# A change to a kernel

A Trainium2 kernel in raw Bass for eight cores. Each change is traced through the code before it is run; then its result is given, and at the end why.

## The inputs

From the reference program:

~~~python
D_MODEL = 1024
BATCH = 8
SEQ = 2048
DEPTH = 4
DEC_BATCH = 128
DEC_SEQ = 1
PAST_LEN = 16384
PAGE_SIZE = 128
CONV_WIDTH = D_MODEL // 2
CONV_HEADS = 8
CONV_K = 3
SSM_WIDTH = D_MODEL // 2
SSM_GROUP = 16
SSM_GROUPS = SSM_WIDTH // SSM_GROUP
SSM_STATE = 64
_FF_RAW = (8 * D_MODEL + 2) // 3
D_FF = ((_FF_RAW + 255) // 256) * 256
N_IN = 3 * CONV_WIDTH + SSM_WIDTH + 2 * D_MODEL
RMS_EPS = 1e-6
DT_MIN = 1e-3
DT_MAX = 1e-1
kernel_name = "gated_conv_s5_hybrid_step"
def setup_inputs(seed: int = 0) -> dict:
    key = jax.random.key(seed)
    ks = jax.random.split(key, 32)
    f32 = jnp.float32
    nrm = lambda k, s, sc: jax.random.normal(k, s, f32) * sc
    lam_im_base = jnp.pi * jnp.arange(SSM_STATE, dtype=f32)
    return {
        "x_prompt": nrm(ks[0], (BATCH, SEQ, D_MODEL), 1.0),
        "x_sample": nrm(ks[1], (DEC_BATCH, DEC_SEQ, D_MODEL), 1.0),
        "state_conv": nrm(ks[2], (DEPTH, DEC_BATCH, CONV_K - 1, CONV_WIDTH), 1.0),
        "state_ssm_re": nrm(ks[3], (DEPTH, DEC_BATCH, SSM_GROUPS, SSM_STATE), 0.5),
        "state_ssm_im": nrm(ks[4], (DEPTH, DEC_BATCH, SSM_GROUPS, SSM_STATE), 0.5),
        "norm1_g": 1.0 + nrm(ks[5], (DEPTH, D_MODEL), 0.02),
        "w_in": nrm(ks[6], (DEPTH, D_MODEL, N_IN), D_MODEL ** -0.5),
        "conv_w": nrm(ks[7], (DEPTH, CONV_K, CONV_WIDTH), CONV_K ** -0.5),
        "conv_b": nrm(ks[8], (DEPTH, CONV_WIDTH), 0.01),
        "ssm_lam_re": -0.5 + nrm(ks[9], (DEPTH, SSM_GROUPS, SSM_STATE), 0.01),
        "ssm_lam_im": lam_im_base + nrm(ks[10], (DEPTH, SSM_GROUPS, SSM_STATE), 0.01),
        "ssm_log_dt": jax.random.uniform(ks[11], (DEPTH, SSM_GROUPS), f32,
                                         math.log(DT_MIN), math.log(DT_MAX)),
        "ssm_b_re": nrm(ks[12], (DEPTH, SSM_GROUPS, SSM_STATE, SSM_GROUP), (2 * SSM_GROUP) ** -0.5),
        "ssm_b_im": nrm(ks[13], (DEPTH, SSM_GROUPS, SSM_STATE, SSM_GROUP), (2 * SSM_GROUP) ** -0.5),
        "ssm_c_re": nrm(ks[14], (DEPTH, SSM_GROUPS, SSM_GROUP, SSM_STATE), SSM_STATE ** -0.5),
        "ssm_c_im": nrm(ks[15], (DEPTH, SSM_GROUPS, SSM_GROUP, SSM_STATE), SSM_STATE ** -0.5),
        "ssm_d": nrm(ks[16], (DEPTH, SSM_WIDTH), 1.0),
        "w_glu": nrm(ks[17], (DEPTH, SSM_WIDTH, SSM_WIDTH), SSM_WIDTH ** -0.5),
        "b_glu": nrm(ks[18], (DEPTH, SSM_WIDTH), 0.01),
        "w_branch": nrm(ks[19], (DEPTH, CONV_WIDTH + SSM_WIDTH, D_MODEL), (D_MODEL // 2) ** -0.5),
        "w_out": nrm(ks[20], (DEPTH, D_MODEL, D_MODEL), (2 * DEPTH * D_MODEL) ** -0.5),
        "norm2_g": 1.0 + nrm(ks[21], (DEPTH, D_MODEL), 0.02),
        "w_gate_up": nrm(ks[22], (DEPTH, D_MODEL, 2 * D_FF), D_MODEL ** -0.5),
        "w_down": nrm(ks[23], (DEPTH, D_FF, D_MODEL), (2 * DEPTH * D_FF) ** -0.5),
        "final_g": 1.0 + nrm(ks[24], (D_MODEL,), 0.02),
    }
~~~

## The kernel

This version passes the check below. Parts that the changes do not touch are left out, as marked.

~~~python
import math
from contextlib import ExitStack
import numpy as np
import concourse.bass as bass
import concourse.mybir as mybir
from concourse.bass_utils import run_bass_kernel_spmd
F32 = mybir.dt.float32
BF16 = mybir.dt.bfloat16
ALU = mybir.AluOpType
AF = mybir.ActivationFunctionType
D = 1024
DEPTH = 4
NS = 16
CW = 512
DFF = 2816
T = 8
NCOL = 1040
EPS = 1e-6
PI = math.pi
SAMPLE_HALF = 1
PTB = {"n1": 0, "n2": 32, "fg": 64, "cw": 72, "cb": 120, "d": 136, "bg": 152}
NPT = 168
FFN_PASSES = ((0, 12), (12, 10))
PRE = {2: 3, 3: 2}
def unit_table(npj=1):
    u = []
    def win(tag, *c):
        u.append((tag, "w_in", 0, 8, list(c)))
# ... lines 29 to 50 left out
UNITS = unit_table()
ULEN = [kt * sum(n for _, n in cols) for (_, _, _, kt, cols) in UNITS]
UOFF = [sum(ULEN[:i]) for i in range(len(ULEN))]
WLEN = sum(ULEN)
class Op:
    __slots__ = ("eng", "fns", "deps", "needed", "val", "sem", "mode", "cost", "prio", "pos", "nbytes", "tab")
TABLE = {"Ln": 1, "Exp": 1, "Gelu": 2, "Sigmoid": 3, "Silu": 4, "Sin": 5}
class Sched:
    ENGS = ("pe", "act", "dve", "pool", "sp")
    def __init__(self):
        self.ops = []
        self.prog = {e: [] for e in self.ENGS}
        self.last_w = {}
        self.readers = {}
        self.last_dma = {}
        self.bias = 0
        self.cur = None
    def group(self):
        self.cur = "open"
    def endgroup(self):
        self.cur = None
    def op(self, eng, fn, reads=(), writes=(), deps=(), dma_sem=None, mode=None, cost=100.0, nbytes=0, tab=0, bias=0):
        d = list(deps)
        for k in reads:
            w = self.last_w.get(k)
            if w is not None:
                d.append(w)
        for k in writes:
            w = self.last_w.get(k)
            if w is not None:
                d.append(w)
            d.extend(self.readers.get(k, ()))
        if dma_sem is not None and dma_sem in self.last_dma:
            d.append(self.last_dma[dma_sem])
        if eng == "pe" and isinstance(self.cur, Op):
            o = self.cur
            assert o.mode == mode
            o.fns.append(fn)
            o.cost += cost
        else:
            o = Op()
            o.eng, o.fns, o.needed, o.val, o.sem = eng, [fn], False, None, dma_sem
            o.mode, o.cost, o.prio, o.nbytes, o.tab = mode, cost, len(self.ops) + self.bias + bias, nbytes, tab
            o.deps = {}
            o.pos = len(self.ops)
            self.ops.append(o)
            if eng == "pe" and self.cur == "open":
                self.cur = o
        for x in d:
            if x is not o:
                o.deps[x.pos] = x
        if dma_sem is not None:
            self.last_dma[dma_sem] = o
        for k in reads:
            self.readers.setdefault(k, []).append(o)
        for k in writes:
            self.last_w[k] = o
            self.readers[k] = []
        return o
    def users(self, keys):
        return [x for k in keys for x in self.readers.get(k, ())]
# ... lines 112 to 208 left out
    def runner(self, e, sems, dsems):
        def body(eng):
            for o in self.prog[e]:
                for x in o.deps:
                    eng.wait_ge(dsems[x.sem] if x.sem is not None else sems[x.eng], x.val)
                for fn in o.fns:
                    ins = fn(eng)
                if o.sem is not None:
                    ins.then_inc(dsems[o.sem], 16)
                elif o.needed:
                    ins.then_inc(sems[e], 1)
        return body
def heapq_push(h, x):
    h.append(x)
    i = len(h) - 1
    while i:
        p = (i - 1) >> 1
        if h[p] <= h[i]:
            break
        h[p], h[i] = h[i], h[p]
        i = p
# ... lines 230 to 246 left out
def build():
    nc = bass.Bass("TRN2", target_bir_lowering=False, dynamic_dma_scratch_size=4096)
    def din(name, shape):
        return nc.dram_tensor(name, list(shape), F32, kind="ExternalInput").ap()
    def dout(name, shape):
        return nc.dram_tensor(name, list(shape), F32, kind="ExternalOutput").ap()
# ... lines 253 to 268 left out
    chd = nc.dram_tensor("chd", [4, 4, 8, 4, 64], F32, kind="Internal").ap()
    es = ExitStack()
    def sb(name, shape, dt=F32):
        return es.enter_context(nc.sbuf_tensor(name, list(shape), dt))
    NSLOT = 6
    X = sb("X", [128, 8, NCOL])
    H = sb("H", [128, 8, NCOL], BF16)
    R = sb("R", [128, 16, NCOL], BF16)
    RING = sb("RING", [128, NSLOT, 2048], BF16)
    NSCR = 10
    SW = 520
    SCR = sb("SCR", [128, NSCR, SW])
    CIN = sb("CIN", [128, 256 + NCOL])
    TW = sb("TW", [128, 2, 16, 128])
    GS = sb("GS", [128, 2, 4, 128])
    HBF = sb("HBF", [128, 2, 2, 4, 129], BF16)
    WBF = sb("WBF", [128, 8, 2, 4, 128], BF16)
    CAF = sb("CAF", [128, 2, 9, 16, 32], BF16)
    KF = sb("KF", [128, 4, 8, 128], BF16)
    BXB = sb("BXB", [128, 2, 16, 32], BF16)
    PRS = sb("PRS", [128, 5, 512])
    AB = sb("AB", [128, 7, 64])
    HC = sb("HC", [128, DEPTH, 2, 16])
    HCR = sb("HCR", [128, 2, 4])
    CONVST = sb("CONVST", [128, DEPTH, 2, 4])
    PT = sb("PT", [128, NPT])
    IDF = sb("IDF", [128, 128])
    ONESB = sb("ONESB", [128, 128], BF16)
    MG2 = sb("MG2", [128, 2])
    EPSC = sb("EPSC", [128, 3])
    SST = sb("SST", [128, 2, 16, NS])
    SSTB = sb("SSTB", [128, 2, 16, NS], BF16)
    SNEW = sb("SNEW", [128, 2, 16, NS])
    SCV = sb("SCV", [128, 2, 4, NS])
    CINS = sb("CINS", [128, 4, NS])
    PS = es.enter_context(nc.psum_tensor("ps", [128, 8, 512], F32))
    NLD = 8
    NST = 8
    sems = {e: es.enter_context(nc.semaphore(f"s_{e}")) for e in Sched.ENGS}
    dsem_names = [f"w{i}" for i in range(NSLOT)] + [f"ld{i}" for i in range(NLD)] + [f"st{i}" for i in range(NST)]
    dsems = {k: es.enter_context(nc.semaphore(f"d_{k}")) for k in dsem_names}
    S = Sched()
    st = {"bank": 0, "nb": 6, "banks": list(range(7)), "scr": 0, "ld": 0, "st": 0}
    def bank():
        lst = st["banks"]
        st["bank"] = (st["bank"] + 1) % len(lst)
        return lst[st["bank"]]
    def scr(n=1):
        i = st["scr"]
        if i + n > NSCR:
            i = 0
        st["scr"] = (i + n) % NSCR
        return i
    def sk(i, n=1):
        return [("scr", i + t) for t in range(n)]
    def pk(*i):
        return [("prs", t) for t in i]
    def groups(c0, n):
        return range(c0 // 128, (c0 + n - 1) // 128 + 1)
    def gk(name, t, c0, n):
        return [(name, t, g) for g in groups(c0, n)]
    def numel(ap):
        m_ = 1
        for x_ in ap.shape[1:]:
            m_ *= x_
        return m_
    def load(out_ap, in_ap, writes, reads=(), deps=()):
        i = st["ld"]
        st["ld"] = (i + 1) % NLD
        return S.op("sp", lambda e: e.dma_start(out=out_ap, in_=in_ap), reads=reads, writes=writes, dma_sem=f"ld{i}",
                    deps=deps, cost=60.0, nbytes=512 * numel(out_ap))
    def store(out_ap, in_ap, reads, writes=()):
        i = st["st"]
        st["st"] = (i + 1) % NST
        return S.op("sp", lambda e: e.dma_start(out=out_ap, in_=in_ap), reads=reads, writes=writes, dma_sem=f"st{i}",
                    cost=60.0, nbytes=512 * numel(in_ap))
    def pmode(lhsT):
        def r_(v):
            return 32 if v <= 32 else (64 if v <= 64 else 128)
        return (r_(lhsT.shape[0]), r_(numel(lhsT)), str(lhsT.dtype))
    def mm(out, lhsT, rhs, start, stop, reads, writes, tag=0, bias=0, **kw):
        n = numel(rhs)
        cost = max(26.0, n * 0.23) if "tile_position" in kw else max(36.0, n / 2.4 + 1.0)
        return S.op("pe", lambda e: e.matmul(out, lhsT=lhsT, rhs=rhs, start=start, stop=stop, **kw),
                    reads=reads, writes=writes, mode=pmode(lhsT) + (tag,), cost=cost, bias=bias)
    def act(out, in_, func, reads, writes, bias_=0, **kw):
        return S.op("act", lambda e: e.activation(out=out, in_=in_, func=func, **kw), reads=reads, writes=writes,
                    cost=180.0 + 0.83 * numel(out), tab=TABLE.get(func.name, 0), bias=bias_)
    def vop(fn, out, reads, writes, bias=0, per=1.04):
        return S.op("dve", fn, reads=reads, writes=writes, cost=155.0 + per * numel(out), bias=bias)
    def tt(out, a, b, op, reads, writes, bias=0):
        return vop(lambda e: e.tensor_tensor(out=out, in0=a, in1=b, op=op), out, reads, writes, bias)
    def ts(out, a, s1, s2, op0, op1, reads, writes):
        return vop(lambda e: e.tensor_scalar(out=out, in0=a, scalar1=s1, scalar2=s2, op0=op0, op1=op1), out, reads, writes)
    def stt(out, a, s, b, op0, op1, reads, writes, bias=0):
        return vop(lambda e: e.scalar_tensor_tensor(out=out, in0=a, scalar=s, in1=b, op0=op0, op1=op1), out, reads, writes,
                   bias, 1.1)
    def cp(out, a, reads, writes):
        return vop(lambda e: e.tensor_copy(out, a), out, reads, writes)
    def bc(ap, dims, off=0):
        return bass.AP(ap.tensor, ap.offset + off, [list(ap.ap[0])] + [list(x) for x in dims])
    def pcol(name, idx):
        r = PTB[name] + idx
        return PT[:, r:r + 1]
    EVICT = -1000000
    LATER = 20000
    def blocks(half):
        if half == SAMPLE_HALF:
            return [(0, 384), (384, 384), (768, 256 + NS)]
        return [(0, 512), (512, 512)]
# ... lines 379 to 381 left out
    def issue_unit(deps=()):
        i = ust["issued"]
        if i >= len(seq):
            return
        _, l, ui = seq[i]
        slot = i % NSLOT
        o, n = UOFF[ui], ULEN[ui]
        S.op("pool", lambda e: e.dma_start(out=RING[:, slot, 0:n], in_=wseq[l, :, o:o + n]),
             writes=[("w", slot)], deps=deps, dma_sem=f"w{slot}", cost=600.0, nbytes=512 * n)
        ust["issued"] = i + 1
    class WU:
        pass
    def next_unit(tag):
        i = ust["next"]
        ui = seq[i][2]
        assert UNITS[ui][0] == tag, (tag, UNITS[ui])
        ust["next"] = i + 1
        w = WU()
        w.n = i
        w.slot = i % NSLOT
        w.kt = UNITS[ui][3]
        w.key = ("w", w.slot)
        w.v = RING[:, w.slot, 0:ULEN[ui]].rearrange("p (k c) -> p k c", k=w.kt)
        return w
    def done_unit(*ws):
        for w in ws:
            over.add(w.n)
        while ust["done"] in over:
            over.discard(ust["done"])
            ust["done"] += 1
            issue_unit()
    def memset(ap, v, writes):
        S.op("pool", lambda e: e.memset(ap, v), writes=writes, cost=100.0 + numel(ap))
    load(AB[:, 4:7, :], lam_in[:, :, :], ["AB"])
# ... lines 416 to 433 left out
        kk = pk(0, 1, 2)
# ... lines 435 to 437 left out
        dt, a, th, e1, x1, x2, c0, s0, c1, s1, den, nr, u1, u2 = (col(z) for z in range(3, 17))
# ... lines 439 to 443 left out
        act(s0, th, AF.Sin, kk, kk, scale=1.0 / 16.0)
# ... lines 445 to 488 left out
    def prep_g(l):
# ... lines 490 to 492 left out
        P = PRS[:, 3, :].rearrange("p (z x) -> p z x", z=2)
        Q = PRS[:, 4, :].rearrange("p (z x) -> p z x", z=2)
# ... lines 495 to 500 left out
        def swap(t):
            return bass.AP(t.tensor, t.offset + 256, [list(t.ap[0]), [-256, 2], [1, 256]])
        def cmul(dst, kd, src, ks, mr, mi, km):
            tt(P, src, mr, ALU.mult, ks + km + ["FFN0"], kP)
            yield
            tt(Q, swap(src), mi, ALU.mult, ks + km, kQ)
            yield
            tt(dst[:, 0, :], P[:, 0, :], Q[:, 0, :], ALU.subtract, kP + kQ, kd)
            yield
            tt(dst[:, 1, :], P[:, 1, :], Q[:, 1, :], ALU.add, kP + kQ, kd)
            yield
# ... lines 512 to 554 left out
        def v4(t):
            return t.rearrange("p z (q c) -> p z q c", q=16)
        def cmul_s(dst, kd, src, ks, zr, zi, conj=False):
            tt(v4(P), v4(src), cmr(zr), ALU.mult, ks + ["AB", "FFN0"], kP)
            yield
            sw = bass.AP(src.tensor, src.offset + 256, [list(src.ap[0]), [-256, 2], [16, 16], [1, 16]])
            tt(v4(Q), sw, cmr(zi), ALU.mult, ks + ["AB"], kQ)
            yield
            tt(dst[:, 0, :], P[:, 0, :], Q[:, 0, :], ALU.add if conj else ALU.subtract, kP + kQ, kd)
            yield
            tt(dst[:, 1, :], P[:, 1, :], Q[:, 1, :], ALU.subtract if conj else ALU.add, kP + kQ, kd)
            yield
        yield from cmul_s(w[cu], kW[cu], stb, kB, 2, 3)
        for g2 in range(2):
            h = slice(64 * g2, 64 * g2 + 64)
            act(BXB[h, :, :, 16 * g2:16 * g2 + 16], v4(w[cu])[h], AF.Copy, kW[cu], ["BXB"])
            yield
        ts(stc[:, 1, :], stc[:, 1, :], -1.0, None, ALU.mult, ALU.bypass, kC + ["FFN0"], kC)
        yield
        src, ks = stc, kC
        for m in range(9):
            for g2 in range(2):
                h = slice(64 * g2, 64 * g2 + 64)
                act(CAF[h, :, m, :, 16 * g2:16 * g2 + 16], v4(src)[h], AF.Copy, ks, ["CAF"])
                yield
            if m < 8:
                cu = 1 - cu
                yield from cmul_s(w[cu], kW[cu], src, ks, 0, 1, conj=True)
                src, ks = w[cu], kW[cu]
        yield "kernels"
        for f in range(4):
            b = 2 + f % 2 if PF["first"] else 7
            S.group()
            for ri in range(2):
                for rg in range(4):
                    q = 4 * f + rg
                    mm(PS[32 * rg:32 * rg + 32, b, 0:256], BXB[:, ri, q, :], CAF[:, ri, 0:8, q, :], ri == 0, ri == 1,
                       ["BXB", "CAF"], [("ps", b)], 0, EVICT, tile_position=(0, 32 * rg))
            S.endgroup()
            yield
            for rg in range(4):
                h = slice(32 * rg, 32 * rg + 32)
                act(KF[h, f, :, 32 * rg:32 * rg + 32], PS[h, b, 0:256].rearrange("p (t c) -> p t c", t=8), AF.Copy,
                    [("ps", b)], [("KF", f)], EVICT)
                yield
            stt(KF[:, f, 0, :], IDF[:], pcol("d", l * 4 + f), KF[:, f, 0, :], ALU.mult, ALU.add, ["IDF", "PT", ("KF", f)], [("KF", f)])
            yield
    def sample_loads(l):
        load(SST[:], sst_in[l], ["SST"])
        load(SCV[:], scv_in[l], ["SCV"])
        act(SSTB[:], SST[:], AF.Copy, ["SST"], ["SSTB"])
        store(sconv_o[l, :, 0], SCV[:, 1], ["SCV"])
    def proj(w, mt, src, name, c0, n, kts=None, b=None):
        if b is None:
            b = bank()
        kts = [(k, k) for k in range(w.kt)] if kts is None else kts
        S.group()
        for i, (kw, ks) in enumerate(kts):
            mm(PS[:, b, 0:n], w.v[:, kw, mt * 128:(mt + 1) * 128], src[:, ks, c0:c0 + n], i == 0, i == len(kts) - 1,
               [w.key] + gk(name, ks, c0, n), [("ps", b)])
        S.endgroup()
        return b
    def proj_by_row(outs, c0, n, bs=None):
        bs = [bank() for _ in outs] if bs is None else bs
        for k in range(8):
            S.group()
            for (w, mt), b in zip(outs, bs):
                mm(PS[:, b, 0:n], w.v[:, k, mt * 128:(mt + 1) * 128], H[:, k, c0:c0 + n], k == 0, k == 7,
                   [w.key] + gk("H", k, c0, n), [("ps", b)])
            S.endgroup()
        return bs
    def norm_block(gname, gidx0, out_h, c0, n, half=None):
        st["nb"] = 13 - st["nb"]
        act(EPSC[:, 2:3], EPSC[:, 0:1], AF.Ln, ["EPSC"] + gk("X", 0, c0, n), ["EPSD"])
        b = st["nb"]
        for kt in range(8):
            act(H[:, kt, c0:c0 + n], X[:, kt, c0:c0 + n], AF.Square, gk("X", kt, c0, n), gk("H", kt, c0, n))
            mm(PS[:, b, 0:n], ONESB[:], H[:, kt, c0:c0 + n], kt == 0, kt == 7, gk("H", kt, c0, n) + ["ONESB"], [("ps", b)], 0, EVICT)
        i = scr()
        act(SCR[:, i, 0:n], PS[:, b, 0:n], AF.Ln, [("ps", b), "EPSC"], sk(i), bias=EPSC[:, 0:1], scale=1.0 / D)
        act(SCR[:, i, 0:n], SCR[:, i, 0:n], AF.Exp, sk(i), sk(i), scale=-0.5)
        for kt in range(8):
            xv = X[:, kt, c0:c0 + n]
            if out_h:
                stt(H[:, kt, c0:c0 + n], xv, pcol(gname, gidx0 + kt), SCR[:, i, 0:n], ALU.mult, ALU.mult,
                    gk("X", kt, c0, n) + ["PT"] + sk(i), gk("H", kt, c0, n))
                continue
            if kt == 0:
                st["scr"] = (i + 1) % NSCR
            o = scr()
            if o == i:
                o = scr()
            stt(SCR[:, o, 0:n], xv, pcol(gname, gidx0 + kt), SCR[:, i, 0:n], ALU.mult, ALU.mult,
                gk("X", kt, c0, n) + ["PT"] + sk(i), sk(o))
            n0 = min(n, 1024 - c0)
            if n0 > 0:
                store(yp[half, :, kt, c0:c0 + n0], SCR[:, o, 0:n0], sk(o))
            if n0 < n:
                store(ysm[:, kt, :], SCR[:, o, max(n0, 0):n], sk(o))
            if half == 0:
                load(X[:, kt, c0:c0 + n], xp[1, :, kt, c0:c0 + n], gk("X", kt, c0, n))
    YA, YS, UT = 0, 4, 8
    MT = [4, 5, 6, 7, 12, 13, 14, 15]
    PF = {"g": None, "first": True}
    def pf_step(n=1):
        g = PF["g"]
        if g is None:
            return
        S.bias = 0 if PF["first"] else LATER
        for _ in range(n):
            try:
                if next(g) == "kernels" and PF["first"]:
                    return True
            except StopIteration:
                PF["g"] = None
                break
        S.bias = 0
    def pf_finish():
        while PF["g"] is not None:
            if pf_step(64):
                break
    SEQ_LH = [(h_, l_) for h_ in range(2) for l_ in range(DEPTH)]
    def add_x(j, c0, n, b):
        tt(X[:, j, c0:c0 + n], X[:, j, c0:c0 + n], PS[:, b, 0:n], ALU.add, gk("X", j, c0, n) + [("ps", b)], gk("X", j, c0, n), EVICT)
    def mixer(half, l):
        blks = blocks(half)
        has_s = half == SAMPLE_HALF
        st["banks"] = [4, 5, 6, 7]
        w0_, w1_ = next_unit("zu"), next_unit("zu")
        for bi, (c0, n) in enumerate(blks):
            bs = proj_by_row([(w0_, 0), (w0_, 1), (w1_, 0), (w1_, 1)], c0, n, [4 * (bi % 2) + z for z in range(4)])
            for f, b in enumerate(bs):
                act(R[:, UT + f, c0:c0 + n], PS[:, b, 0:n], AF.Copy, [("ps", b)], gk("R", UT + f, c0, n))
        done_unit(w0_, w1_)
        def stage_b(f):
            for hf in range(2):
                S.group()
                for s in range(T):
                    m = T - 1 - s
                    for ri in range(2):
                        for rg in (hf, hf + 2):
                            h = slice(32 * rg, 32 * rg + 32)
                            c = 256 * (rg % 2) + 128 * ri
                            mm(PS[:, rg // 2, c:c + 128], WBF[h, m, ri, f, :], R[h, UT + f, s * 128:(s + 1) * 128],
                               hf == 0 and s == 0 and ri == 0, s == T - 1, ["WBF", ("R", UT + f, s)], [("ps", rg // 2)],
                               tag=hf, tile_position=(32 * rg, 0), skip_group_check=True)
                S.endgroup()
        def scan(f):
            hb = f % 2
            gsk, hbk, hck = ["GS"], [("HBF", hb)], [("HC", l, f)]
            qs = slice(4 * f, 4 * f + 4)
            v1 = PRS[:, 0:2, :].rearrange("p r (q k) -> p r q k", q=4)
            v2 = PRS[:, 2:4, :].rearrange("p r (q k) -> p r q k", q=4)
            k1, k2 = pk(0, 1), pk(2, 3)
            p0 = PS[:, 0, 0:1]
            psg = bass.AP(p0.tensor, p0.offset, [list(p0.ap[0]), [128, 2], [256, 4], [1, 128]])
            psx = bass.AP(p0.tensor, p0.offset + 128, [list(p0.ap[0]), [-128, 2], [256, 4], [1, 128]])
            pb = [("ps", 0), ("ps", 1)]
            Cb = bc(TW[:, 0, qs, :], [[0, 2], [128, 4], [1, 128]])
            Sb = bc(TW[:, 1, qs, :], [[0, 2], [128, 4], [1, 128]])
            g = GS
            tt(v1, psg, Cb, ALU.mult, pb + ["TW"], k1)
            tt(v2, psx, Sb, ALU.mult, pb + ["TW"], k2)
            tt(g[:, 0], v1[:, 0], v2[:, 0], ALU.add, k1 + k2, [("GS", 0)])
            tt(g[:, 1], v1[:, 1], v2[:, 1], ALU.subtract, k1 + k2, [("GS", 1)])
            rt = R[:, 12 + hb, 0:1024].bitcast(F32)
            rt4 = rt.rearrange("p (q k) -> p q k", q=4)
            kr = gk("R", 12 + hb, 0, NCOL)
            r8 = AB[:, 6, 16 * l + 4 * f:16 * l + 4 * f + 4]
            act(rt4[:, :, 1:128], bc(r8, [[1, 4], [0, 127]]), AF.Copy, ["AB"], kr)
            act(rt4[:, :, 0:1], bc(r8, [[1, 4], [1, 1]]), AF.Copy, ["AB"], kr, scale=0.0)
            if half:
                act(HBF[:, hb, :, :, 0:1], HC[:, l, :, qs].rearrange("p r (q o) -> p r q o", o=1), AF.Copy, hck, hbk)
                tt(HCR[:, :, :], HC[:, l, :, qs], bc(r8, [[0, 2], [1, 4]]), ALU.mult, hck + ["AB"], ["HCR"])
                g1 = g[:, :, :, 0]
                tt(g1, g1, HCR[:, :, :], ALU.add, ["HCR", ("GS", 0), ("GS", 1)], [("GS", 0), ("GS", 1)])
            for ri in range(2):
                vop(lambda e, ri=ri: e.tensor_tensor_scan(
                    out=g[:, ri].rearrange("p q k -> p (q k)"), data0=rt, data1=g[:, ri].rearrange("p q k -> p (q k)"),
                    initial=HC[:, l, ri, 4 * f:4 * f + 1], op0=ALU.mult, op1=ALU.add),
                    g[:, ri], [("GS", ri)] + kr + hck, [("GS", ri, q) for q in range(4)], 0, 2.3)
            gk_ = [("GS", ri) for ri in range(2)] + [("GS", ri, q) for ri in range(2) for q in range(4)]
            g0 = GS[:, 0, 0, 0:1]
            gx = bass.AP(g0.tensor, g0.offset + 512, [list(g0.ap[0]), [-512, 2], [128, 4], [1, 128]])
            tt(v1, g[:, :, :, :], Cb, ALU.mult, gk_ + ["TW"], k1)
            tt(v2, gx, Sb, ALU.mult, gk_ + ["TW"], k2 + gk_)
            tt(HBF[:, hb, 0, :, 1:129], v1[:, 0], v2[:, 0], ALU.subtract, k1 + k2, hbk)
            tt(HBF[:, hb, 1, :, 1:129], v1[:, 1], v2[:, 1], ALU.add, k1 + k2, hbk)
            o1 = lambda t: t[:, :, 127]
            tt(HC[:, l, 0, qs], o1(v1[:, 0]), o1(v2[:, 0]), ALU.subtract, k1 + k2, hck)
            tt(HC[:, l, 1, qs], o1(v1[:, 1]), o1(v2[:, 1]), ALU.add, k1 + k2, hck)
        def conv_proj(w, f):
            for bi, (c0, n) in enumerate(blks):
                early = f == 0 and bi == 0 and len(blks) == 2
                bv = proj(w, 1, H, "H", c0, n, b=3 if early else None)
                bc_ = proj(w, 0, H, "H", c0, n, b=2 if early else None)
                iv = scr()
                act(SCR[:, iv, 0:n], PS[:, bv, 0:n], AF.Copy, [("ps", bv)], sk(iv))
                tt(CIN[:, 256 + c0:256 + c0 + n], PS[:, bc_, 0:n], SCR[:, iv, 0:n], ALU.mult, [("ps", bc_)] + sk(iv), ["CIN"], EVICT)
        def conv_rest(wb_, f):
            w0, w1, w2, cb = pcol("cw", l * 12 + f), pcol("cw", l * 12 + 4 + f), pcol("cw", l * 12 + 8 + f), pcol("cb", l * 4 + f)
            ia = scr(2)
            acc = bass.AP(SCR[:].tensor, SCR[:, ia, :].offset, [list(SCR[:].ap[0]), [1, NCOL]])
            ka = sk(ia, 2)
            ncol = 1040 if has_s else 1024
            row = lambda a: CIN[:, 128 * a:128 * a + 256].rearrange("p (r k) -> p r k", r=2)
            kc = [("CONVST", l, f)]
            act(acc[:, 0:ncol], CIN[:, 256:256 + ncol], AF.Identity, ["CIN", "PT"], ka, scale=w2, bias=cb)
            act(row(0)[:, :, 1:128], row(8)[:, :, 0:127], AF.Copy, ["CIN"], ["CINW"])
            if half:
                act(row(0)[:, :, 0:1], CONVST[:, l, :, f:f + 1], AF.Copy, kc, ["CINW"])
            act(CONVST[:, l, :, f:f + 1], row(8)[:, :, 127:128], AF.Copy, ["CIN"], kc)
            rd = ["CIN", "CINW", "PT"] + ka
            stt(acc[:, 0:1024], CIN[:, 128:1152], w1, acc[:, 0:1024], ALU.mult, ALU.add, rd, ka)
            stt(acc[:, 0:1024], CIN[:, 0:1024], w0, acc[:, 0:1024], ALU.mult, ALU.add, rd, ka)
            if has_s:
                sa = acc[:, 1024:1040]
                act(CINS[:, f, :], CIN[:, 1280:1296], AF.Copy, ["CIN"], ["CINS"])
                stt(sa, SCV[:, 1, f, :], w1, sa, ALU.mult, ALU.add, ["SCV", "PT"] + ka, ka)
                stt(sa, SCV[:, 0, f, :], w0, sa, ALU.mult, ALU.add, ["SCV", "PT"] + ka, ka)
            for (c0, n) in blks:
                b = proj(wb_, f % 2, H, "H", c0, n)
                tt(R[:, YA + f, c0:c0 + n], acc[:, c0:c0 + n], PS[:, b, 0:n], ALU.mult, ka + [("ps", b)], gk("R", YA + f, c0, n), EVICT)
        def stage_a(f):
            for bi in range(2):
                S.group()
                for tau in range(T):
                    j0 = max(4 * bi, tau)
                    if j0 > 4 * bi + 3:
                        continue
                    nn = (4 * bi + 4 - j0) * 128
                    mm(PS[:, 2 + bi, (j0 - 4 * bi) * 128:512], KF[:, f, tau, :], R[:, UT + f, (j0 - tau) * 128:(j0 - tau) * 128 + nn],
                       tau == 0, False, [("KF", f)] + gk("R", UT + f, (j0 - tau) * 128, nn), [("ps", 2 + bi)], skip_group_check=True)
                S.endgroup()
        def stage_d(f):
            hb = f % 2
            for bi in range(2):
                S.group()
                for j in range(4):
                    for ri in range(2):
                        for rg in range(4):
                            mm(PS[32 * rg:32 * rg + 32, 2 + bi, j * 128:(j + 1) * 128], CAF[:, ri, 4 * bi + j + 1, 4 * f + rg, :], HBF[:, hb, ri, rg, 0:128],
                               False, j == 3 and ri == 1, ["CAF", ("HBF", hb)], [("ps", 2 + bi)], tile_position=(0, 32 * rg), skip_group_check=True)
                S.endgroup()
            for bi in range(2):
                act(R[:, YS + f, 512 * bi:512 * bi + 512], PS[:, 2 + bi, :], AF.Gelu, [("ps", 2 + bi)], gk("R", YS + f, 512 * bi, 512))
        def sample_ssm():
            ar = bc(AB[:, 0, 16 * l:16 * l + 16], [[1, 16], [0, NS]])
            ai = bc(AB[:, 1, 16 * l:16 * l + 16], [[1, 16], [0, NS]])
            i = scr()
            t1 = SCR[:, i, 0:256].rearrange("p (q t) -> p q t", t=NS)
            t2 = SCR[:, i, 256:512].rearrange("p (q t) -> p q t", t=NS)
            kk = sk(i)
            for ri in range(2):
                tt(t1, SST[:, ri], ar, ALU.mult, ["SST", "AB"], kk)
                tt(t2, SST[:, 1 - ri], ai, ALU.mult, ["SST", "AB"], kk)
                tt(SNEW[:, ri], t1, t2, ALU.subtract if ri == 0 else ALU.add, kk, ["SNEW"])
            for hf in range(2):
                S.group()
                for f in range(4):
                    for ri in range(2):
                        for rg in (hf, hf + 2):
                            h = slice(32 * rg, 32 * rg + 32)
                            c = (rg % 2) * 128 + f * 32 + ri * NS
                            mm(PS[:, rg // 2, c:c + NS], WBF[h, 0, ri, f, :], R[h, UT + f, 1024:1024 + NS],
                               hf == 0 and f == 0 and ri == 0, True, ["WBF", ("R", UT + f, 8)], [("ps", rg // 2)],
                               tag=hf, tile_position=(32 * rg, 0), skip_group_check=True)
                S.endgroup()
            for ri in range(2):
                for bk in range(2):
                    dst = SNEW[:, ri].rearrange("p (f b h) t -> p b h f t", f=4, b=2)[:, bk]
                    src = PS[:, bk, 0:256].rearrange("p (h f r t) -> p r h f t", h=2, f=4, r=2)[:, ri]
                    tt(dst, dst, src, ALU.add, [("ps", bk), "SNEW"], ["SNEW"])
            b = 2
            S.group()
            for f in range(4):
                mm(PS[:, b, NS * f:NS * f + NS], KF[:, f, 0, :], R[:, UT + f, 1024:1024 + NS], f == 0, False,
                   [("KF", f), ("R", UT + f, 8)], [("ps", b)], skip_group_check=True)
            S.endgroup()
            S.group()
            for f in range(4):
                for ri in range(2):
                    for rg in range(4):
                        mm(PS[32 * rg:32 * rg + 32, b, NS * f:NS * f + NS], CAF[:, ri, 1, 4 * f + rg, :], SSTB[:, ri, 4 * f + rg, :],
                           False, ri == 1, ["CAF", "SSTB"], [("ps", b)], tile_position=(0, 32 * rg), skip_group_check=True)
            S.endgroup()
            act(R[:, YS:YS + 4, 1024:1024 + NS], PS[:, b, 0:4 * NS].rearrange("p (f t) -> p f t", f=4), AF.Gelu, [("ps", b)],
                [("R", YS + f, 8) for f in range(4)])
            store(sconv_o[l, :, 1], CINS[:], ["CINS"])
            store(ssn_o[l], SNEW[:], ["SNEW"])
        wbz = None
        for f in range(4):
# ... lines 847 to 849 left out
                wbz = next_unit("zb")
            conv_proj(wc, f)
            done_unit(wc)
            if PF["first"]:
                pf_finish()
                PF["first"] = False
            stage_a(f)
            scan(f)
            stage_d(f)
            conv_rest(wbz, f)
            if f % 2:
                done_unit(wbz)
        if has_s:
            sample_ssm()
        def slot():
            i = scr()
            return SCR[:, i, :], sk(i)
        def gate(w, c0, n, slots=None):
            bga = proj(w, 0, H, "H", c0, n)
            bgs = proj(w, 1, H, "H", c0, n)
            sa, sb_ = (slot(), slot()) if slots is None else slots
            act(sa[0][:, 0:n], PS[:, bga, 0:n], AF.Sigmoid, [("ps", bga)], sa[1])
            act(sb_[0][:, 0:n], PS[:, bgs, 0:n], AF.Sigmoid, [("ps", bgs)], sb_[1])
            return sa, sb_
        def merge(w, j, sa, sb_, c0, n):
            boa = proj(w, j % 2, R, "R", c0, n, kts=[(k, YA + k) for k in range(4)])
            bob = proj(w, j % 2, R, "R", c0, n, kts=[(4 + k, UT + k) for k in range(4)])
            (va, ka), (vb, kb) = (sa[0][:, 0:n], sa[1]), (sb_[0][:, 0:n], sb_[1])
            tt(va, va, PS[:, boa, 0:n], ALU.mult, ka + [("ps", boa)], ka)
            tt(vb, vb, PS[:, bob, 0:n], ALU.mult, kb + [("ps", bob)], kb)
            tt(R[:, MT[j], c0:c0 + n], va, vb, ALU.add, ka + kb, gk("R", MT[j], c0, n))
        npj = PRE[len(blks)]
        free = [(SCR[:, i, :], sk(i)) for i in range(8)] + [(R[:, z, :].bitcast(F32), gk("R", z, 0, NCOL)) for z in (14, 15)]
        pre = {}
# ... lines 884 to 897 left out
        for (c0, n) in blks:
# ... lines 899 to 913 left out
        for j in range(8):
# ... lines 915 to 926 left out
            if j % 2:
                done_unit(wbr)
    def wout_and_norm(half, l):
        blks = blocks(half)
        st["banks"] = list(range(6))
        ws = [next_unit("wo") for _ in range(2)]
        def out(w, jh, c0, n):
            for mt in range(2):
                b = proj(w, mt, R, "R", c0, n, kts=[(k, MT[k]) for k in range(8)])
                add_x(2 * jh + mt, c0, n, b)
        for (c0, n) in blks:
            for jh in range(2):
                out(ws[jh], jh, c0, n)
        done_unit(*ws)
        ws = [next_unit("wo") for _ in range(2)]
        for (c0, n) in blks:
            for jh in range(2):
                out(ws[jh], 2 + jh, c0, n)
            norm_block("n2", l * 8, True, c0, n)
        done_unit(*ws)
    def ffn(half, l, tail):
        blks = blocks(half)
        st["banks"] = list(range(7))
        def glu_out(bg, bu, ti, c0, n):
            i = scr()
            act(SCR[:, i, 0:n], PS[:, bg, 0:n], AF.Silu, [("ps", bg)], sk(i))
            tt(R[:, ti, c0:c0 + n], SCR[:, i, 0:n], PS[:, bu, 0:n], ALU.mult, sk(i) + [("ps", bu)],
               gk("R", ti, c0, n) + (["FFN0"] if t0 == 0 and ti == 1 else []))
        for pi, (t0, nt) in enumerate(FFN_PASSES):
            k0 = 0
            if pi == 0:
                wa, wb_ = next_unit("fgu"), next_unit("fgu")
                for bi, (c0, n) in enumerate(blks):
                    bs = proj_by_row([(wa, 0), (wa, 1), (wb_, 0), (wb_, 1)], c0, n, [4 * (bi % 2) + z for z in range(4)])
                    glu_out(bs[0], bs[1], 0, c0, n)
                    glu_out(bs[2], bs[3], 1, c0, n)
                done_unit(wa, wb_)
                k0 = 2
            for ti in range(k0, nt):
                w = next_unit("fgu")
                for (c0, n) in blks:
                    bg = proj(w, 0, H, "H", c0, n)
                    bu = proj(w, 1, H, "H", c0, n)
                    glu_out(bg, bu, ti, c0, n)
                    pf_step(PFN)
                done_unit(w)
            js = range(8) if pi == 0 else range(4)
            for j in js:
                w = next_unit("fd")
                for (c0, n) in blks:
                    b = proj(w, 0, R, "R", c0, n)
                    add_x(j, c0, n, b)
                    pf_step(PFN)
                done_unit(w)
            if pi == 1:
                pf_finish()
                st["banks"] = list(range(6))
                ws = [next_unit("fd") for _ in range(4)]
                for (c0, n) in blks:
                    for j in range(4, 8):
                        b = proj(ws[j - 4], 0, R, "R", c0, n)
                        add_x(j, c0, n, b)
                    tail(c0, n)
                done_unit(*ws)
    PFN = 4
    xl = []
    for bi, (c0, n) in enumerate(blocks(0)):
        for kh in range(4):
            xl.append(load(X[:, 2 * kh:2 * kh + 2, c0:c0 + n], xp[0, :, 2 * kh:2 * kh + 2, c0:c0 + n],
                           [k for kt in (2 * kh, 2 * kh + 1) for k in gk("X", kt, c0, n)], deps=xl[kh:kh + 1] if bi else ()))
        if bi == 0:
            issue_unit(xl[1:2])
            issue_unit(xl[2:3])
    for i in range(2, NSLOT):
        issue_unit(xl[4 + min(i - 2, 3):5 + min(i - 2, 3)])
    params()
    PF["g"] = prep_g(0)
    for (c0, n) in blocks(0):
        norm_block("n1", 0, True, c0, n)
    pf_finish()
    for idx, (half, l) in enumerate(SEQ_LH):
        if half == SAMPLE_HALF:
            sample_loads(l)
        mixer(half, l)
        st["banks"] = list(range(7))
        wout_and_norm(half, l)
        if idx + 1 < len(SEQ_LH):
            PF["g"] = prep_g(SEQ_LH[idx + 1][1])
        def tail(c0, n):
            if l + 1 < DEPTH:
                norm_block("n1", (l + 1) * 8, True, c0, n)
                return
            norm_block("fg", 0, False, c0, n, half)
            if half == 0:
                if c0 == 0:
                    norm_block("n1", 0, True, *blocks(1)[0])
        ffn(half, l, tail)
        if half == 0 and l + 1 == DEPTH:
            load(X[:, :, 1024:1040], xs[:, :, :], [("X", kt, 8) for kt in range(8)])
            for (c0, n) in blocks(1)[1:]:
                norm_block("n1", 0, True, c0, n)
    store(hc_o[:, :, :, :], HC[:], [("HC", l_, f) for l_ in range(DEPTH) for f in range(4)])
    store(pconv_o[:, :, :, :], CONVST[:], [("CONVST", l_, f) for l_ in range(DEPTH) for f in range(4)])
# ... lines 1030 to 1041 left out
_NC = None
def kernel(**inp):
    global _NC
    if _NC is None:
        _NC = build()
    nc = _NC
    def f(a):
        return np.ascontiguousarray(np.asarray(a, dtype=np.float32))
# ... lines 1050 to 1056 left out
    def rows(a, per):
        return f(a).reshape(-1, 128).T[:, :per]
# ... lines 1059 to 1098 left out
~~~

## The check

Each version is built for the chip and then run in the instruction-level simulator with its race detector on. The run must end, and the outputs must be finite and agree with the reference within bounds. A version can fail by a data race, a semaphore race, a deadlock, NaN or inf, wrong values, a read of memory that it has not written, or a refusal by the build. The simulator fills memory that was never written with NaN and refuses most reads of bytes that still belong to an earlier tile.

## Change 1, to the kernel above

~~~diff
--- before.py
+++ after.py
@@ -348,7 +348,7 @@
         return (r_(lhsT.shape[0]), r_(numel(lhsT)), str(lhsT.dtype))
     def mm(out, lhsT, rhs, start, stop, reads, writes, tag=0, bias=0, **kw):
         n = numel(rhs)
-        cost = max(26.0, n * 0.23) if "tile_position" in kw else max(36.0, n / 2.4 + 1.0)
+        cost = max(7.0, n * 0.108) if "tile_position" in kw else max(36.0, n / 2.4 + 1.0)
         return S.op("pe", lambda e: e.matmul(out, lhsT=lhsT, rhs=rhs, start=start, stop=stop, **kw),
                     reads=reads, writes=writes, mode=pmode(lhsT) + (tag,), cost=cost, bias=bias)
     def act(out, in_, func, reads, writes, bias_=0, **kw):
@@ -583,7 +583,7 @@
                 src, ks = w[cu], kW[cu]
         yield "kernels"
         for f in range(4):
-            b = 2 + f % 2 if PF["first"] else 7
+            b = 6 + f % 2 if PF["first"] else 7
             S.group()
             for ri in range(2):
                 for rg in range(4):
@@ -687,18 +687,16 @@
                 act(R[:, UT + f, c0:c0 + n], PS[:, b, 0:n], AF.Copy, [("ps", b)], gk("R", UT + f, c0, n))
         done_unit(w0_, w1_)
         def stage_b(f):
-            for hf in range(2):
-                S.group()
-                for s in range(T):
-                    m = T - 1 - s
-                    for ri in range(2):
-                        for rg in (hf, hf + 2):
-                            h = slice(32 * rg, 32 * rg + 32)
-                            c = 256 * (rg % 2) + 128 * ri
-                            mm(PS[:, rg // 2, c:c + 128], WBF[h, m, ri, f, :], R[h, UT + f, s * 128:(s + 1) * 128],
-                               hf == 0 and s == 0 and ri == 0, s == T - 1, ["WBF", ("R", UT + f, s)], [("ps", rg // 2)],
-                               tag=hf, tile_position=(32 * rg, 0), skip_group_check=True)
-                S.endgroup()
+            S.group()
+            for s in range(T):
+                m = T - 1 - s
+                for ri in range(2):
+                    for rg in range(4):
+                        h = slice(32 * rg, 32 * rg + 32)
+                        mm(PS[:, rg, 128 * ri:128 * ri + 128], WBF[h, m, ri, f, :], R[h, UT + f, s * 128:(s + 1) * 128],
+                           s == 0 and ri == 0, s == T - 1, ["WBF", ("R", UT + f, s)], [("ps", rg)],
+                           tile_position=(32 * rg, 0), skip_group_check=True)
+            S.endgroup()
         def scan(f):
             hb = f % 2
             gsk, hbk, hck = ["GS"], [("HBF", hb)], [("HC", l, f)]
@@ -707,9 +705,9 @@
             v2 = PRS[:, 2:4, :].rearrange("p r (q k) -> p r q k", q=4)
             k1, k2 = pk(0, 1), pk(2, 3)
             p0 = PS[:, 0, 0:1]
-            psg = bass.AP(p0.tensor, p0.offset, [list(p0.ap[0]), [128, 2], [256, 4], [1, 128]])
-            psx = bass.AP(p0.tensor, p0.offset + 128, [list(p0.ap[0]), [-128, 2], [256, 4], [1, 128]])
-            pb = [("ps", 0), ("ps", 1)]
+            psg = bass.AP(p0.tensor, p0.offset, [list(p0.ap[0]), [128, 2], [512, 4], [1, 128]])
+            psx = bass.AP(p0.tensor, p0.offset + 128, [list(p0.ap[0]), [-128, 2], [512, 4], [1, 128]])
+            pb = [("ps", z) for z in range(4)]
             Cb = bc(TW[:, 0, qs, :], [[0, 2], [128, 4], [1, 128]])
             Sb = bc(TW[:, 1, qs, :], [[0, 2], [128, 4], [1, 128]])
             g = GS
@@ -745,9 +743,8 @@
             tt(HC[:, l, 1, qs], o1(v1[:, 1]), o1(v2[:, 1]), ALU.add, k1 + k2, hck)
         def conv_proj(w, f):
             for bi, (c0, n) in enumerate(blks):
-                early = f == 0 and bi == 0 and len(blks) == 2
-                bv = proj(w, 1, H, "H", c0, n, b=3 if early else None)
-                bc_ = proj(w, 0, H, "H", c0, n, b=2 if early else None)
+                bv = proj(w, 1, H, "H", c0, n)
+                bc_ = proj(w, 0, H, "H", c0, n)
                 iv = scr()
                 act(SCR[:, iv, 0:n], PS[:, bv, 0:n], AF.Copy, [("ps", bv)], sk(iv))
                 tt(CIN[:, 256 + c0:256 + c0 + n], PS[:, bc_, 0:n], SCR[:, iv, 0:n], ALU.mult, [("ps", bc_)] + sk(iv), ["CIN"], EVICT)
@@ -775,29 +772,29 @@
             for (c0, n) in blks:
                 b = proj(wb_, f % 2, H, "H", c0, n)
                 tt(R[:, YA + f, c0:c0 + n], acc[:, c0:c0 + n], PS[:, b, 0:n], ALU.mult, ka + [("ps", b)], gk("R", YA + f, c0, n), EVICT)
-        def stage_a(f):
-            for bi in range(2):
+        def stage_y(f):
+            hb = f % 2
+            for b in range(4):
                 S.group()
                 for tau in range(T):
-                    j0 = max(4 * bi, tau)
-                    if j0 > 4 * bi + 3:
+                    j0 = max(2 * b, tau)
+                    if j0 > 2 * b + 1:
                         continue
-                    nn = (4 * bi + 4 - j0) * 128
-                    mm(PS[:, 2 + bi, (j0 - 4 * bi) * 128:512], KF[:, f, tau, :], R[:, UT + f, (j0 - tau) * 128:(j0 - tau) * 128 + nn],
-                       tau == 0, False, [("KF", f)] + gk("R", UT + f, (j0 - tau) * 128, nn), [("ps", 2 + bi)], skip_group_check=True)
+                    nn = (2 * b + 2 - j0) * 128
+                    mm(PS[:, b, 256 + (j0 - 2 * b) * 128:512], KF[:, f, tau, :], R[:, UT + f, (j0 - tau) * 128:(j0 - tau) * 128 + nn],
+                       tau == 0, False, [("KF", f)] + gk("R", UT + f, (j0 - tau) * 128, nn), [("ps", b)], skip_group_check=True)
                 S.endgroup()
-        def stage_d(f):
-            hb = f % 2
-            for bi in range(2):
+            for b in range(4):
                 S.group()
-                for j in range(4):
+                for j in range(2):
                     for ri in range(2):
                         for rg in range(4):
-                            mm(PS[32 * rg:32 * rg + 32, 2 + bi, j * 128:(j + 1) * 128], CAF[:, ri, 4 * bi + j + 1, 4 * f + rg, :], HBF[:, hb, ri, rg, 0:128],
-                               False, j == 3 and ri == 1, ["CAF", ("HBF", hb)], [("ps", 2 + bi)], tile_position=(0, 32 * rg), skip_group_check=True)
+                            mm(PS[32 * rg:32 * rg + 32, b, 256 + j * 128:384 + j * 128], CAF[:, ri, 2 * b + j + 1, 4 * f + rg, :], HBF[:, hb, ri, rg, 0:128],
+                               False, j == 1 and ri == 1, ["CAF", ("HBF", hb)], [("ps", b)], tile_position=(0, 32 * rg), skip_group_check=True)
                 S.endgroup()
             for bi in range(2):
-                act(R[:, YS + f, 512 * bi:512 * bi + 512], PS[:, 2 + bi, :], AF.Gelu, [("ps", 2 + bi)], gk("R", YS + f, 512 * bi, 512))
+                act(R[:, YS + f, 512 * bi:512 * bi + 512].rearrange("p (b c) -> p b c", b=2), PS[:, 2 * bi:2 * bi + 2, 256:512], AF.Gelu,
+                    [("ps", 2 * bi), ("ps", 2 * bi + 1)], gk("R", YS + f, 512 * bi, 512))
         def sample_ssm():
             ar = bc(AB[:, 0, 16 * l:16 * l + 16], [[1, 16], [0, NS]])
             ai = bc(AB[:, 1, 16 * l:16 * l + 16], [[1, 16], [0, NS]])
@@ -809,23 +806,22 @@
                 tt(t1, SST[:, ri], ar, ALU.mult, ["SST", "AB"], kk)
                 tt(t2, SST[:, 1 - ri], ai, ALU.mult, ["SST", "AB"], kk)
                 tt(SNEW[:, ri], t1, t2, ALU.subtract if ri == 0 else ALU.add, kk, ["SNEW"])
-            for hf in range(2):
-                S.group()
-                for f in range(4):
-                    for ri in range(2):
-                        for rg in (hf, hf + 2):
-                            h = slice(32 * rg, 32 * rg + 32)
-                            c = (rg % 2) * 128 + f * 32 + ri * NS
-                            mm(PS[:, rg // 2, c:c + NS], WBF[h, 0, ri, f, :], R[h, UT + f, 1024:1024 + NS],
-                               hf == 0 and f == 0 and ri == 0, True, ["WBF", ("R", UT + f, 8)], [("ps", rg // 2)],
-                               tag=hf, tile_position=(32 * rg, 0), skip_group_check=True)
-                S.endgroup()
+            S.group()
+            for f in range(4):
+                for ri in range(2):
+                    for rg in range(4):
+                        h = slice(32 * rg, 32 * rg + 32)
+                        c = f * 32 + ri * NS
+                        mm(PS[:, rg, c:c + NS], WBF[h, 0, ri, f, :], R[h, UT + f, 1024:1024 + NS],
+                           f == 0 and ri == 0, True, ["WBF", ("R", UT + f, 8)], [("ps", rg)],
+                           tile_position=(32 * rg, 0), skip_group_check=True)
+            S.endgroup()
+            pb = [("ps", z) for z in range(4)]
             for ri in range(2):
-                for bk in range(2):
-                    dst = SNEW[:, ri].rearrange("p (f b h) t -> p b h f t", f=4, b=2)[:, bk]
-                    src = PS[:, bk, 0:256].rearrange("p (h f r t) -> p r h f t", h=2, f=4, r=2)[:, ri]
-                    tt(dst, dst, src, ALU.add, [("ps", bk), "SNEW"], ["SNEW"])
-            b = 2
+                dst = SNEW[:, ri].rearrange("p (f r) t -> p r f t", f=4)
+                src = PS[:, 0:4, 0:128].rearrange("p g (f r t) -> p r g f t", f=4, r=2)[:, ri]
+                tt(dst, dst, src, ALU.add, pb + ["SNEW"], ["SNEW"])
+            b = bank()
             S.group()
             for f in range(4):
                 mm(PS[:, b, NS * f:NS * f + NS], KF[:, f, 0, :], R[:, UT + f, 1024:1024 + NS], f == 0, False,
@@ -853,12 +849,13 @@
             if PF["first"]:
                 pf_finish()
                 PF["first"] = False
-            stage_a(f)
             scan(f)
-            stage_d(f)
+            if f:
+                stage_y(f - 1)
             conv_rest(wbz, f)
             if f % 2:
                 done_unit(wbz)
+        stage_y(3)
         if has_s:
             sample_ssm()
         def slot():
~~~

### Trace

1. The hunks, in order.
 - `mm`: the cost estimate for tiled matmuls becomes `max(7.0, n * 0.108)`.
 - `prep_g`: the first-layer kernel banks go from 2/3 to 6/7.
 - `stage_b`: one group replaces two; row tile rg writes bank rg, columns 0:256. Tags are gone.
 - `scan`: `psg`/`psx` step 512 per rg instead of 256; `pb` covers banks 0 to 3.
 - `conv_proj`: the `early` banks 2/3 are gone; `bank()` is always used.
 - `stage_y` replaces `stage_a` and `stage_d`: banks 0 to 3, columns 256:512, with Gelu reading two banks per instruction.
 - `sample_ssm`: banks 0 to 3, columns 0:128; two adds instead of four; the output bank comes from `bank()`.
 - Mixer loop: `scan(f)`, then `stage_y(f - 1)`, with `stage_y(3)` after the loop.

2. Cost. It feeds only the list scheduler's timing. Every order that matters is recorded by `S.op` from `last_w` and `readers`, and `runner` waits on each entry of `o.deps`. The scheduler body and the pruning of waits are left out; nothing in the diff touches them. A different order among independent ops remains covered by the recorded dependencies.

3. `stage_b`, trips. At s=0, ri=0, rg=0..3, banks 0,1,2,3 each get columns 0:128 with start true. At s=0, ri=1 each gets 128:256 with start false. At s=7, m=0 the last adds arrive. Does ri=1 add onto stale data? The Trainium skill's PSUM page says the first flagged matmul clears the bits of the whole 2 KiB bank over the written quadrants, here all four, so 128:256 is overwritten first and accumulated from s=1. Closed.

4. Why did the old code split by hf with a tag? Row tiles 0 and 1 shared bank 0, and 2 and 3 shared bank 1; different row tiles of one tiling mode may not write one bank and quadrant at the same time. Now `PS[:, rg, ...]` with `tile_position=(32 * rg, 0)` gives each row tile its own bank, so dropping the tag is sound. Mode assertion: every lhsT is [32, 128] BF16 with tag 0, so `o.mode == mode` holds.

5. Does another PE row tile write one of these banks just before or after with only queue order between? Before `stage_b(f+1)`, banks 0 to 3 were written by `stage_y(f-1)` and then read by Gelu, so the ACT wait stands between. After it, `scan` reads all four banks on DVE before `stage_y` writes. At f=0 the preceding user is the "zu" projection, whose banks are each copied out by ACT. `readers` supplies those edges. Closed.

6. `scan` addressing. Old flat offset: bank rg//2 plus 256*(rg%2), which is 256*rg. New: 512*rg, matching `[512, 4]`. `psg` takes ri at +0/+128; `psx` starts at +128 and steps -128, giving im then re. The last element is 3*512+255=1791, inside bank 3. Each is still a partition dim plus three free dims. Each `tt` has one PSUM input, the other being TW in SBUF, which respects VectorE's one PSUM tensor input. Reading several banks in one instruction is allowed on this chip by the skill's advanced details page.

7. Does anything overwrite banks 0 to 3 between `stage_b(f)` and `scan(f)`? The call of `stage_b` is in the left-out lines 847 to 849, ahead of `conv_proj`. In between come `conv_proj` and, once, `pf_finish`. `conv_proj` now draws from `st["banks"] = [4, 5, 6, 7]`. `early` would have put a start into banks 2/3, which now hold rg=2 and rg=3 results; it is removed. The first-layer KF matmuls would also have hit 2/3; they moved to 6/7. Later `prep_g` runs use bank 7 during ffn, and norms use 6/7. Nothing remains on 0 to 3.

8. KF on banks 6/7 against `conv_proj` on 4..7. Kernel matmuls carry EVICT priority; could they jump a projection whose bank is unread? Their write of `("ps", 6)` depends on that bank's last writer and readers, and priority cannot cross a dependency. KF f=0 and f=2 share bank 6, with four ACT copies between. Closed.

9. `stage_y` convolution part. b=0: tau=0 has j0=0, nn=256, output 256:512, input 0:256; tau=1 has j0=1, nn=128, output 384:512, input 0:128; tau=2 is skipped. b=2: tau=4 has j0=4, nn=256, input 0:256; tau=5 has j0=5, nn=128, output 384:512. b=3: tau=0 input 768:1024; tau=7 has j0=7, nn=128, output 384:512, input 0:128. All correct. Only tau=0 has start, and it covers the full 256 columns, so later taus accumulate.

10. That start clears the bits of columns 0:256 as well. Are these values still needed? The data survive, and `scan(f)` has read them: the write of `("ps", b)` depends on `scan(f)`'s two PSUM reads, because `scan(f)` is recorded before `stage_y(f - 1)`. The next `stage_b` starts afresh. Closed.

11. State part: output `256 + j * 128:384 + j * 128`, CAF index 2b+j+1. b=0, j=0 gives 1; b=3, j=1 gives 8, within 9. Its matmuls have start false and land on bits set by the convolution in every quadrant. The (128,128) and (128,32) modes sit in separate groups, so the assertion holds. Nothing else writes banks 0 to 3 between the four convolution groups and the four state groups.

12. Delay by one f. `stage_y(f - 1)` reads `HBF[(f-1)%2]`; `scan(f)` wrote only `HBF[f%2]`. For f=1: scan(1) writes buffer 1, stage_y(0) reads buffer 0; scan(2) rewrites buffer 0 afterwards, ordered by `("HBF", 0)`. The last, `stage_y(3)`, reads buffer 1. R rows UT+f are inputs of stage_y; rewriting them comes after the loop under the same R keys. CAF and KF for the next layer are rewritten in a later `prep_g`, recorded after. Row YS+3 is written by `stage_y(3)` before `sample_ssm` and before the following consumers. Closed.

13. Gelu. bi=0 takes banks 0,1, columns 256:512: j=0,1 then 2,3, into R columns 0:512 viewed as (2, 256). bi=1 takes banks 2,3 into 512:1024. Sizes match and both bank keys are listed. Could ACT collide with DVE in those banks? DVE's scan reads precede the PE writes that ACT waits for, and the next scan waits for `stage_b(f+1)`, which waits for Gelu.

14. `sample_ssm`. Bank rg, c = f*32 + ri*16; the last is 96+16, ending at 128. Start is at f=0, ri=0 only, and every piece has its own columns, so clear bits make the rest overwrite. `dst` is (r, f, t) with q=4f+r; `src` is (g, f, t) after choosing ri: 4x4x16 both, g being rg. One PSUM input, SBUF output. `b = bank()` gives 4..7, outside the four banks; its first KF matmul clears the bank, its four column pieces overwrite, and the CAF group adds to them, then ACT reads. The row-tiled matmuls wait on `stage_y(3)`'s Gelu through `("ps", 0..3)`.

15. Weighing. Hidden users of banks after the loop still pass through `("ps", b)` keys, and `prep_g`'s other lines do not change. The riskiest new access is `stage_y`'s start in a bank whose lower half holds `stage_b` results; it closes on `scan(f)` being recorded first with `pb = [("ps", z) for z in range(4)]`. No fault was found in ordering, addressing or accumulation, so the forecast is that the version passes.

Verdict before the run: it passes the check (chance of passing: 93 in 100).

### Result

The version passed the check. It also gave the right result on a Trainium2 chip.

## Why change 1 passed

A near version failed with a data race:

~~~text
PsumBankConflict: PSUM bank conflict (core 0): DVE READ(ps) and the earlier Activation READ(ps) both use PSUM bank 2, partitions 0-31, and nothing orders them: the earlier instruction is Activation instruction #114 and engine DVE is only synchronized with Activation instructions through #113.
Prior Instruction I-28072 : ACT Activation out=[dt.bfloat16@KF_set+2048:[[4096, 32], [128, 8], [1, 32]]] in=[dt.float32@ps_set+1024:[[4096, 32], [1, 256]], 0, 1, 0] func=ActivationFunctionType.Copy  update:S[s_act]++1
[cut]
~~~

From that version to this one (the hunks that bear on the fault; 7 others are left out):

~~~diff
--- before.py
+++ after.py
@@ -585,5 +584,5 @@
         yield "kernels"
         for f in range(4):
-            b = 2 + f % 2 if PF["first"] else 7
+            b = 6 + f % 2 if PF["first"] else 7
             S.group()
             for ri in range(2):
~~~

The most fragile point is what stands in banks 0 to 3 between `stage_b(f)` and `scan(f)`. `stage_b` now leaves row tile rg in bank rg, columns 0:256, and `scan` reads all four banks. In the first layer, `pf_finish()` is recorded just before `scan(0)`. No printed line between them calls `stage_b`, so its call must be earlier, in the left-out lines. `b = 6 + f % 2 if PF["first"] else 7` keeps the kernel matmuls out of those banks.

The near version has `2 + f % 2`. Its message names ACT reading `ps_set+1024` (bank 2) and writing `KF_set+2048`: the f=2, rg=0 copy. The DVE reader is likely a product in `scan(0)`. By the code, `S.op` gives a read a dependency on the last writer only, so two readers of one key are not ordered; `scan` waits for the kernel matmul, not for the ACT copies. The Trainium skill's PSUM page says two engines on one bank and quadrant collide even when both only read.

Those matmuls also write 0:256 of banks 2 and 3, exactly the rg=2 and rg=3 results, so wrong values would likely follow (not run). With 6/7, earlier projections are separated by the key dependencies, and `conv_proj` no longer forces 2/3.

The trace in hindsight. The forecast was right. Step 7 decided it: it saw that the kernel matmuls "would also have hit 2/3" and had moved to 6/7. It saw the overwrite but not the unordered ACT and DVE reads that the message reports. Step 5 is false for one trip: "Before `stage_b(f+1)`, banks 0 to 3 were written by `stage_y(f-1)`" fails at f=0, where `if f:` skips `stage_y`; the last users before `stage_b(1)` are `scan(0)`'s DVE reads, whose reader edges order it. Step 2 is too strong where it says "Every order that matters is recorded by `S.op`": two readers of one PSUM bank on different engines get no edge, and that is the order the near version lacked. Step 7 relied on left-out lines for the call of `stage_b`, though the printed order from `pf_finish()` to `scan(f)` confirms it. The pass settles the open doubt about the unprinted scheduler body for this build, and the chip run gave the right result.

To carry over. When a change lets matmul results occupy more PSUM banks until a later read, list every other writer and reader of those banks recorded in between, helper steps of the first layer included, and remember that a dependency tracker of this kind does not order two readers of one bank.
